# Two-layer trunk: forgetting attention, retention and squared-ReLU feed-forward

A Trainium2 kernel in Tile, and a series of changes to it. Each change is traced through the code, then its result is given.

Each of two layers opens three SBUF pools in turn beside the lasting pools `cp`, `act` and `wp`. The first projects values, forget logits and the retention heads from `xT`; the second runs attention over eight heads in 32 steps, where `front` makes scores and softmax, `back` transposes the probabilities and `values` multiplies them by the value rows; the third does the output projection, layer norms and feed-forward. TensorE multiplies mostly float32r high and low parts, most of them made by `split` on ScalarE and VectorE, and `fill` and `need` interleave the later query and key projections with attention. Queries, keys and values pass through the DRAM tiles `q_d`, `k_d` and `v_d`. Tiles of one tag share a fixed number of slots, and semaphores derived from each tile's reads and writes order the engines.

## The inputs

The reference program's inputs, by name, type and shape:

~~~text
x: float32 [1, 1024, 1024]
w_in: float32 [2, 1024, 3592]
w_out: float32 [2, 1024, 1024]
w_ff1: float32 [2, 1024, 4096]
w_ff2: float32 [2, 4096, 1024]
ln1_g: float32 [2, 1024]
ln1_b: float32 [2, 1024]
ln2_g: float32 [2, 1024]
ln2_b: float32 [2, 1024]
b_forget: float32 [2, 8]
ret_gn_g: float32 [2, 4, 128]
~~~

## The kernel

This version passes the check below.

~~~python
from contextlib import ExitStack
import numpy as np
import concourse.bass as bass
import concourse.tile as tile
from concourse import mybir
from concourse._compat import with_exitstack
F32 = mybir.dt.float32
F32R = mybir.dt.float32r
BF16 = mybir.dt.bfloat16
AF = mybir.ActivationFunctionType
ALU = mybir.AluOpType
PSUM = bass.MemoryType.PSUM
DRAM = bass.MemoryType.DRAM
P = 128
S = 1024
D = 1024
L = 2
FH, FD = 8, 64
RH, RD = 4, 128
NT = S // P
C_FQ, C_FK, C_FV = 0, 512, 1024
C_RQ, C_RK, C_RV, C_RG = 1544, 2056, 2568, 3080
ALPHA = (2 * L) ** 0.25
EPS = 1e-5
NEG = -1.0e30
BIG = 3.0e38
NM = 32
CHUNKS = [[2 * c, 2 * c + 1] for c in range(14)] + [[28, 29, 30, 31]]
CUT1 = 0
CUT2 = 0
CUT_FROM = 5
LN_LAG = 1
TR_LAG = 2
ACT_SLOTS = 11
RING = 4
AHEAD = 2
SC_BUFS = 4
PT_BUFS = 3
DEPTH = 1
LAG = 2
FILL = (18, 18, 18, 18, 18, 18, 4, 4)
QK_STEPS = 36
def _consts():
    half = RD // 2
    inv = np.float32(10000.0) ** (-np.arange(half, dtype=np.float32) / np.float32(half))
    ang = np.arange(S, dtype=np.float32)[:, None] * inv.astype(np.float32)[None, :]
    rope = np.stack([np.cos(ang), np.sin(ang)], axis=1).astype(np.float32)
    eye = np.eye(P, dtype=np.float32)
    j, i = np.meshgrid(np.arange(P), np.arange(P), indexing="ij")
    keep = (j <= i).astype(np.float32)
    neg = np.where(i <= j, 0.0, NEG).astype(np.float32)
    tok = np.arange(S, dtype=np.float64)
    gam = 1.0 - 2.0 ** (-5.0 - np.arange(RH, dtype=np.float64))
    gq = gam[None, :] ** (tok[:, None] - S / 2)
    gk = gam[None, :] ** (S / 2 - tok[:, None]) * RD**-0.5
    def cols(g):
        return g.astype(np.float32).reshape(NT, P, RH).transpose(1, 0, 2).reshape(P, NT * RH)
    cst = np.concatenate([eye, keep, keep, neg, cols(gq), cols(gk)], axis=1)
    return np.ascontiguousarray(cst), np.ascontiguousarray(rope)
@with_exitstack
def hybrid_trunk(ctx: ExitStack, tc, x, w_in, w_out, w_ff1, w_ff2, ln1_g, ln1_b, ln2_g, ln2_b,
                 b_forget, ret_gn_g, cst_d, rope_d, out):
    nc = tc.nc
    A, V, G, PE, SP = nc.scalar, nc.vector, nc.gpsimd, nc.tensor, nc.sync
    cp = ctx.enter_context(tc.tile_pool(name="cp", bufs=1))
    act = ctx.enter_context(tc.tile_pool(name="act", bufs=ACT_SLOTS))
    wp = ctx.enter_context(tc.tile_pool(name="wp", bufs=RING))
    dp = ctx.enter_context(tc.tile_pool(name="dp", bufs=1, space=DRAM))
    ps_mm = ctx.enter_context(tc.tile_pool(name="psmm", bufs=2, space=PSUM))
    ps_qk = ctx.enter_context(tc.tile_pool(name="psqk", bufs=2, space=PSUM))
    ps_tr = ctx.enter_context(tc.tile_pool(name="pstr", bufs=2, space=PSUM))
    ps_pv = ctx.enter_context(tc.tile_pool(name="pspv", bufs=2, space=PSUM))
    cst = cp.tile([P, 576], F32, tag="cst", name="cst")
    SP.dma_start(cst, cst_d)
    ident = cst[:, 0:128]
    keep2 = cst[:, 128:384]
    gq = cst[:, 512:544]
    gk = cst[:, 544:576]
    ibf = cp.tile([P, P], BF16, tag="ibf", name="ibf")
    V.tensor_copy(ibf, ident)
    mbf = cp.tile([P, P], BF16, tag="mbf", name="mbf")
    V.tensor_copy(mbf, cst[:, 384:512])
    half = cp.tile([P, 2], F32, tag="half", name="half")
    V.memset(half, -0.5)
    ones = cp.tile([FH, 512], F32, tag="ones", name="ones")
    V.memset(ones, 1.0)
    q_d = dp.tile([FH, 2, FD, S], F32R, tag="q_d", name="q_d")
    k_d = dp.tile([FH, 2, FD, S], F32R, tag="k_d", name="k_d")
    v_d = dp.tile([S, FH, 2, FD], F32R, tag="v_d", name="v_d")
    c_d = dp.tile([FH, S], F32, tag="c_d", name="c_d")
    r_d = dp.tile([S, RH * RD], F32, tag="r_d", name="r_d")
    x_d = dp.tile([S, D], F32, tag="x_d", name="x_d")
    uid = [0]
    def nm(s):
        uid[0] += 1
        return f"{s}_{uid[0]}"
    rot = [0]
    def bank():
        rot[0] += 1
        if rot[0] % 2:
            return ps_mm.tile([P, 512], F32, tag="mm", name=nm("mm"))
        return ps_qk.tile([P, 512], F32, tag="qk", name=nm("qk"))
    waiting = []
    def defer(n, fn):
        waiting.append([n, fn])
    def tick():
        now = []
        for it in waiting:
            it[0] -= 1
            if it[0] <= 0:
                now.append(it)
        for it in now:
            waiting.remove(it)
        for it in now:
            it[1]()
    def settle():
        while waiting:
            tick()
    def split(hi, lo, src, scale=1.0):
        if scale == 1.0:
            A.copy(hi, src)
            V.tensor_tensor(lo, src, hi.bitcast(F32), op=ALU.subtract)
        else:
            A.mul(hi, src, scale)
            V.scalar_tensor_tensor(lo, src, scale, hi.bitcast(F32), op0=ALU.mult, op1=ALU.subtract)
    specs, order = {}, []
    def spec(key, ap):
        specs[key] = ap
        order.append(key)
    for l in range(L):
        wi = w_in[l].rearrange("(k p) c -> p k c", p=P)
        wo = w_out[l].rearrange("(k p) c -> p k c", p=P)
        w1 = w_ff1[l].rearrange("(k p) c -> p k c", p=P)
        def block(name, c0, n):
            for g in range(2):
                spec((l, name, g), wi[:, 4 * g : 4 * g + 4, c0 : c0 + n])
        block("va", C_FV, 256)
        block("vb", C_FV + 256, 264)
        for r in range(2):
            for name, c0 in (("rq", C_RQ), ("rk", C_RK), ("rg", C_RG), ("rv", C_RV)):
                block((name, r), c0 + 256 * r, 256)
        for p in range(FH // 2):
            for name, c0 in (("fq", C_FQ), ("fk", C_FK)):
                spec((l, name, p), wi[:, :, c0 + 128 * p : c0 + 128 * p + 128])
        for dq in range(4):
            for g in (1, 0):
                spec((l, "wo", dq, g), wo[:, 4 * g : 4 * g + 4, 256 * dq : 256 * dq + 256])
        for i, c in enumerate(CHUNKS):
            for cc in CHUNKS[0:2] if i == 0 else CHUNKS[i + 1 : i + 2]:
                for m in cc:
                    spec((l, "w1", m), w1[:, :, P * m : P * m + P])
            for m in c:
                spec((l, "w2", m), w_ff2[l][P * m : P * m + P, :].unsqueeze(1))
    place = {k: n for n, k in enumerate(order)}
    loaded, emitted = {}, [0]
    def load_next():
        key = order[emitted[0]]
        emitted[0] += 1
        src = specs[key]
        _, kk, cc = src.shape
        st = wp.tile([P, kk, cc], F32, tag="wst", name=nm("wst"), bufs=2)
        SP.dma_start(st, src)
        hi = wp.tile([P, kk, cc], F32R, tag="whi", name=nm("whi"))
        lo = wp.tile([P, kk, cc], F32R, tag="wlo", name=nm("wlo"))
        split(hi, lo, st)
        loaded[key] = (hi, lo)
    def weight(*key):
        while emitted[0] < min(len(order), place[key] + 1 + AHEAD):
            load_next()
        return loaded.pop(key)
    def mm3(ps, lhs, rhs, ks, first=True, last=True):
        n = len(ks)
        for i, k in enumerate(ks):
            for j, (a, b) in enumerate(((1, 0), (0, 1), (0, 0))):
                PE.matmul(ps, lhs(a, k), rhs(b, k), start=first and i == 0 and j == 0,
                          stop=last and i == n - 1 and j == 2)
    class Tokens:
        def __init__(self, pool, tag):
            self.t = {}
            self.pool, self.tag = pool, tag
        def tile(self, part, g, h):
            key = (part, g, h)
            if key not in self.t:
                self.t[key] = self.pool.tile([P, 4, 512], F32R, tag=self.tag, name=nm(self.tag))
            return self.t[key]
        def at(self, part, k, t0, n):
            t = self.t[(part, k // 4, t0 // 512)]
            return t[:, k % 4, t0 % 512 : t0 % 512 + n]
    def transpose_in(dst, src, tt, groups=2):
        for g in range(groups):
            tr = ps_tr.tile([P, 4, P], F32, tag="tr", name=nm("tr"))
            for j in range(4):
                PE.transpose(tr[:, j, :], src[:, (4 * g + j) * P : (4 * g + j + 1) * P], ident)
            o = (tt % 4) * P
            split(dst.tile(0, g, tt // 4)[:, :, o : o + P], dst.tile(1, g, tt // 4)[:, :, o : o + P], tr)
    def rstd_of(pool, mv, n):
        sd = pool.tile([P, n], F32, tag="sd", name=nm("sd"), bufs=2)
        G.tensor_scalar(sd, mv[:, :, 1], EPS, 1.0, op0=ALU.add, op1=ALU.mult)
        rs = pool.tile([P, n], F32, tag="rs", name=nm("rs"), bufs=2)
        G.tensor_tensor(rs, sd, half[:, 0:n], op=ALU.pow)
        nb = pool.tile([P, n], F32, tag="nb", name=nm("nb"), bufs=2)
        V.scalar_tensor_tensor(nb, mv[:, :, 0], -1.0, rs, op0=ALU.mult, op1=ALU.mult)
        return rs, nb
    def layernorm(pool, z, st, g, b, cut=0):
        mv = pool.tile([P, 1, 2], F32, tag="mv", name=nm("mv"), bufs=2)
        V.bn_aggr(mv[:, 0, :], st)
        rs, nb = rstd_of(pool, mv, 1)
        A.activation(z, z, AF.Identity, bias=nb, scale=rs)
        V.tensor_tensor(z, z, g, op=ALU.mult)
        if cut:
            V.tensor_tensor(z[:, 0:cut], z[:, 0:cut], b[:, 0:cut], op=ALU.add)
        G.tensor_tensor(z[:, cut:D], z[:, cut:D], b[:, cut:D], op=ALU.add)
    def rows(ap, n):
        return ap.partition_broadcast(n)
    def project_values(l, xT, pool, prepare):
        wv = [weight(l, "va", g) for g in range(2)]
        def store(ps, t0, nt, h0):
            vt = pool.tile([P, nt, 4, 2, FD], F32R, tag="vt", name=nm("vt"), bufs=2)
            src = ps.rearrange("p (a b d) -> p a b d", b=2, d=FD)
            v4 = vt.rearrange("p t (a b) s d -> p (t a) (b s) d", b=2)
            split(v4[:, :, 0:4:3, :], v4[:, :, 1:3, :], src)
            dst = v_d[t0 * P : (t0 + nt) * P, h0 : h0 + 4, :, :]
            SP.dma_start(dst.rearrange("(t p) h s d -> p t (h s d)", p=P).bitcast(F32),
                         vt.rearrange("p t h s d -> p t (h s d)").bitcast(F32))
        for tp in range(NT // 2):
            prepare(tp + 1)
            ps = bank()
            for j in range(2):
                mm3(ps[:, 256 * j : 256 * j + 256], lambda a, k: xT.at(a, k, (2 * tp + j) * P, P),
                    lambda b, k: wv[k // 4][b][:, k % 4, :], range(8))
            store(ps, 2 * tp, 2, 0)
            tick()
        wv = [weight(l, "vb", g) for g in range(2)]
        bf = pool.tile([P, FH], F32, tag="bf", name=nm("bf"), bufs=1)
        SP.dma_start(bf, rows(b_forget[l], P))
        z = pool.tile([P, NT, FH], F32, tag="z", name=nm("z"), bufs=1)
        for tt in range(NT):
            ps = bank()
            mm3(ps[:, 0:264], lambda a, k: xT.at(a, k, tt * P, P), lambda b, k: wv[k // 4][b][:, k % 4, :], range(8))
            store(ps[:, 0:256], tt, 1, 4)
            V.tensor_tensor(z[:, tt, :], ps[:, 256:264], bf, op=ALU.add)
        return z
    def forget_sums(z, pool):
        zf = z.rearrange("p t h -> p (t h)")
        n = NT * FH
        def t(name):
            return pool.tile([P, n], F32, tag=name, name=nm(name), bufs=1)
        na, e, u, d, ru, ln, sp = (t(s) for s in ("f_na", "f_e", "f_u", "f_d", "f_ru", "f_ln", "f_sp"))
        V.scalar_tensor_tensor(na, zf, -1.0, zf, op0=ALU.mult, op1=ALU.min)
        A.activation(e, na, AF.Exp)
        V.tensor_scalar(u, e, 1.0, None, op0=ALU.add)
        V.scalar_tensor_tensor(d, u, -1.0, e, op0=ALU.add, op1=ALU.subtract)
        V.reciprocal(ru, u)
        A.activation(ln, u, AF.Ln)
        V.tensor_tensor(d, d, ru, op=ALU.mult)
        V.tensor_tensor(ln, ln, d, op=ALU.subtract)
        V.scalar_tensor_tensor(sp, zf, 0.0, ln, op0=ALU.min, op1=ALU.subtract)
        sums = pool.tile([FH, S], F32, tag="f_c", name=nm("f_c"), bufs=1)
        def finish():
            for g in range(2):
                tr = ps_tr.tile([FH, 512], F32, tag="tr", name=nm("tr"))
                for j in range(4):
                    tt = 4 * g + j
                    PE.transpose(tr[:, j * P : (j + 1) * P], sp[:, tt * FH : (tt + 1) * FH], ident)
                V.tensor_tensor_scan(sums[:, 512 * g : 512 * g + 512], ones, tr,
                                     0.0 if g == 0 else sums[:, 511:512], op0=ALU.mult, op1=ALU.subtract)
            SP.dma_start(c_d, sums)
        defer(2, finish)
    def retention(l, r, xT, pool, cos, sin, gn):
        def project(name):
            w = [weight(l, (name, r), g) for g in range(2)]
            for tp in range(NT // 2):
                ps = bank()
                for j in range(2):
                    mm3(ps[:, 256 * j : 256 * j + 256], lambda a, k: xT.at(a, k, (2 * tp + j) * P, P),
                        lambda b, k: w[k // 4][b][:, k % 4, :], range(8))
                yield tp, ps
                tick()
        def rotate(name, gt, natural):
            trans = []
            def turn(nat):
                tr = ps_tr.tile([P, 2, 2, P], F32, tag="tr", name=nm("tr"))
                for h in range(2):
                    for j in range(2):
                        PE.transpose(tr[:, h, j, :], nat[:, j, h].rearrange("p a d -> p (a d)"), ident)
                tq = pool.tile([P, 2, 2, P], F32, tag="t" + name, name=nm("t" + name), bufs=4)
                A.copy(tq, tr)
                trans.append(tq)
            for tp, ps in project(name):
                p4 = ps.rearrange("p (t h a d) -> p t h a d", t=2, h=2, a=2)
                ra = pool.tile([P, 2, 2, 2, 64], F32, tag="ra", name=nm("ra"), bufs=2)
                rb = pool.tile([P, 2, 2, 2, 64], F32, tag="rb", name=nm("rb"), bufs=2)
                for j in range(2):
                    tt = 2 * tp + j
                    for h in range(2):
                        sc = gt[:, tt * RH + 2 * r + h : tt * RH + 2 * r + h + 1]
                        for o, tab in ((ra, cos), (rb, sin)):
                            V.scalar_tensor_tensor(o[:, j, h], p4[:, j, h], sc,
                                                   tab[:, tt, :].unsqueeze(1).broadcast_to([P, 2, 64]),
                                                   op0=ALU.mult, op1=ALU.mult)
                nat = pool.tile([P, 2, 2, 2, 64], F32, tag="n" + name, name=nm("n" + name), bufs=4 if natural is not None else 2)
                for j in range(2):
                    G.tensor_tensor(nat[:, j, :, 0, :], ra[:, j, :, 0, :], rb[:, j, :, 1, :], op=ALU.subtract)
                    G.tensor_tensor(nat[:, j, :, 1, :], ra[:, j, :, 1, :], rb[:, j, :, 0, :], op=ALU.add)
                if natural is not None:
                    natural.append(nat)
                defer(2, lambda nat=nat: turn(nat))
            return trans
        qT = rotate("rq", gq, None)
        kn = []
        kT = rotate("rk", gk, kn)
        gates = []
        for tp, ps in project("rg"):
            gt = pool.tile([P, 2, 256], F32, tag="gt", name=nm("gt"), bufs=4)
            A.activation(gt.rearrange("p a b -> p (a b)"), ps, AF.Silu)
            for j in range(2):
                G.tensor_tensor(gt[:, j, :], gt[:, j, :], gn[:, 256 * r : 256 * r + 256], op=ALU.mult)
            gates.append(gt)
        states = {}
        def scores(tp, j, vt):
            tt = 2 * tp + j
            pa = ps_tr.tile([P, 512], F32, tag="tr", name=nm("tr"))
            for h in range(2):
                PE.matmul(pa[:, h * P : h * P + P], kT[tp][:, h, j, :], qT[tp][:, h, j, :], start=True, stop=True)
            if tt < NT - 1:
                for h in range(2):
                    PE.matmul(pa[:, 256 + h * P : 256 + h * P + P], kn[tp][:, j, h].rearrange("p a d -> p (a d)"),
                              vt[:, j, h, :], start=True, stop=True)
            inner = pool.tile([P, 256], F32, tag="inner", name=nm("inner"), bufs=2)
            V.tensor_tensor(inner, pa[:, 0:256], keep2, op=ALU.mult)
            if tt < NT - 1:
                states[tt + 1] = pool.tile([P, 256], F32, tag="state", name=nm("state"), bufs=3)
                if tt == 0:
                    V.tensor_copy(states[1], pa[:, 256:512])
                else:
                    V.tensor_tensor(states[tt + 1], states[tt], pa[:, 256:512], op=ALU.add)
            return inner
        def outputs(tp, j, vt, inner):
            tt = 2 * tp + j
            po = ps_pv.tile([P, 512], F32, tag="pv", name=nm("pv"))
            for h in range(2):
                hs = slice(h * P, h * P + P)
                PE.matmul(po[:, hs], inner[:, hs], vt[:, j, h, :], start=True, stop=tt == 0)
                if tt > 0:
                    PE.matmul(po[:, hs], qT[tp][:, h, j, :], states[tt][:, hs], start=False, stop=True)
            st = pool.tile([P, 2, 6], F32, tag="rst", name=nm("rst"), bufs=2)
            mv = pool.tile([P, 2, 2], F32, tag="rmv", name=nm("rmv"), bufs=2)
            for h in range(2):
                V.bn_stats(st[:, h, :], po[:, h * P : h * P + P])
                V.bn_aggr(mv[:, h, :], st[:, h, :])
            rs, nb = rstd_of(pool, mv, 2)
            on = pool.tile([P, 256], F32, tag="on", name=nm("on"), bufs=2)
            for h in range(2):
                hs = slice(h * P, h * P + P)
                A.activation(on[:, hs], po[:, hs], AF.Identity, bias=nb[:, h : h + 1], scale=rs[:, h : h + 1])
            G.tensor_tensor(on, on, gates[tp][:, j, :], op=ALU.mult)
            SP.dma_start(r_d[tt * P : tt * P + P, 256 * r : 256 * r + 256], on)
        def core(tp, vt):
            inner = [scores(tp, j, vt) for j in range(2)]
            defer(1, lambda: [outputs(tp, j, vt, inner[j]) for j in range(2)])
        for tp, ps in project("rv"):
            vt = pool.tile([P, 2, 2, P], F32, tag="rvt", name=nm("rvt"), bufs=3)
            A.copy(vt.rearrange("p a b c -> p (a b c)"), ps)
            defer(2, lambda tp=tp, vt=vt: core(tp, vt))
    def project_qk(l, p, xT):
        for name, dst, scale in (("fq", q_d, FD**-0.5), ("fk", k_d, 1.0)):
            w = weight(l, name, p)
            for hf in range(2):
                ps = ps_mm.tile([P, 512], F32, tag="mm", name=nm("mm"))
                for k in range(8):
                    mm3(ps, lambda a, k: w[a][:, k, :], lambda b, k: xT.at(b, k, 512 * hf, 512), [k], k == 0, k == 7)
                    yield
                ev = wp.tile([P, 2, 512], F32R, tag="ev", name=nm("ev"), bufs=1)
                split(ev[:, 0, :], ev[:, 1, :], ps, scale)
                for a in range(2):
                    SP.dma_start(dst[2 * p + a, :, :, 512 * hf : 512 * hf + 512].rearrange("s d n -> d s n").bitcast(F32),
                                 ev[64 * a : 64 * a + 64].bitcast(F32))
                tick()
                yield
    def ret_transposes(mr, pool):
        for tt in range(NT):
            t = pool.tile([P, RH * RD], F32, tag="rl", name=nm("rl"), bufs=1)
            SP.dma_start(t, r_d[tt * P : tt * P + P, :])
            transpose_in(mr, t, tt, groups=1)
            yield
    def attention(pool, mixes, fill, need):
        pv, heads, pvq = {}, {}, []
        def load(h):
            if h % 2 == 0:
                need(h // 2)
            qs = pool.tile([P, S], F32R, tag="qs", name=nm("qs"), bufs=2)
            SP.dma_start(qs.bitcast(F32), q_d[h].rearrange("s d n -> (s d) n").bitcast(F32))
            ks = []
            for part in range(2):
                kt = pool.tile([P, S], F32R, tag=f"ks{part}", name=nm("ks"), bufs=2)
                for a in range(2):
                    SP.dma_start(kt[64 * a : 64 * a + 64].bitcast(F32), k_d[h, part].bitcast(F32))
                ks.append(kt)
            vp = pool.tile([P, NT, P], F32R, tag="vp", name=nm("vp"), bufs=2)
            SP.dma_start(vp.bitcast(F32), v_d[:, h].rearrange("(t p) s d -> p t (s d)", p=P).bitcast(F32))
            ncb = pool.tile([P, S], F32, tag="ncb", name=nm("ncb"), bufs=1)
            SP.dma_start(ncb, rows(c_d[h], P))
            ref = pool.tile([P, 4], F32, tag="ref", name=nm("ref"), bufs=2)
            G.tensor_scalar(ref, ncb.rearrange("p (a b) -> p a b", b=256)[:, :, 0], -1.0, 1.0, op0=ALU.mult, op1=ALU.mult)
            heads[h] = (qs, ks, ncb, ref, vp)
        def front(h, qq):
            if h not in heads:
                load(h)
            qs, ks, ncb, ref, _ = heads[h]
            n = 256 * (qq + 1)
            rel = pool.tile([P, S], F32, tag="rel", name=nm("rel"), bufs=2)
            G.tensor_scalar(rel[:, 0:n], ncb[:, 0:n], ref[:, qq : qq + 1], 1.0, op0=ALU.add, op1=ALU.mult)
            probs = []
            for rb in (2 * qq, 2 * qq + 1):
                ne = (rb + 1) * P
                sc = pool.tile([P, S], F32, tag="sc", name=nm("sc"), bufs=SC_BUFS)
                mx = None
                for c0 in range(0, n, 512):
                    w = min(512, n - c0)
                    we = min(w, ne - c0)
                    ps = ps_qk.tile([P, 512], F32, tag="qk", name=nm("qk"))
                    last = c0 + w == n
                    for part in range(2):
                        PE.matmul(ps[:, 0:w], qs[:, rb * P : rb * P + P], ks[part][:, c0 : c0 + w],
                                  start=part == 0, stop=part == 1 and not last)
                    if last:
                        o = rb * P - c0
                        PE.matmul(ps[:, o : o + P], ibf, mbf, start=False, stop=True)
                    m2 = pool.tile([P, 1], F32, tag="mx", name=nm("mx"), bufs=6)
                    V.tensor_tensor_reduce(out=sc[:, c0 : c0 + we], in0=ps[:, 0:we], in1=rel[:, c0 : c0 + we], scale=-1.0,
                                           scalar=BIG if mx is None else mx, op0=ALU.add, op1=ALU.min, accum_out=m2)
                    mx = m2
                sm = pool.tile([P, 1], F32, tag="sm", name=nm("sm"), bufs=4)
                A.activation(sc[:, 0:ne], sc[:, 0:ne], AF.Exp, bias=mx, scale=-1.0, accum_out=sm)
                ri = pool.tile([P, 1], F32, tag="ri", name=nm("ri"), bufs=4)
                V.reciprocal(ri, sm)
                G.tensor_scalar(sc[:, 0:ne], sc[:, 0:ne], ri, 1.0, op0=ALU.mult, op1=ALU.mult)
                probs.append(sc)
            return probs
        def back(h, qq, probs):
            for jp in range(qq + 1):
                diag = jp == qq
                tr = ps_tr.tile([P, 4, P], F32, tag="tr", name=nm("tr"))
                js = (2 * jp + 1, 2 * jp) if diag else (2 * jp, 2 * jp + 1)
                for i, j in enumerate(js):
                    for rb in range(2):
                        if diag and i == 0 and rb == 0:
                            continue
                        PE.transpose(tr[:, 2 * i + rb, :], probs[rb][:, j * P : j * P + P], ident)
                pt = [pool.tile([P, 4, P], F32R, tag=f"pt{a}", name=nm("pt"), bufs=PT_BUFS) for a in range(2)]
                f = 1 if diag else 0
                if diag:
                    for a in range(2):
                        G.memset(pt[a][:, 0, :].bitcast(F32), 0.0)
                split(pt[0][:, f:4, :], pt[1][:, f:4, :], tr[:, f:4, :])
                pvq.append((h, qq, jp, js, pt))
                if len(pvq) > LAG:
                    values(*pvq.pop(0))
        def values(h, qq, jp, js, pt):
            p, e = h // 2, h % 2
            diag = jp == qq
            hq = qq // 2
            if (h, hq) not in pv:
                pv[(h, hq)] = ps_pv.tile([P, 512], F32, tag="pv", name=nm("pv"))
            ob = pv[(h, hq)]
            vp = heads[h][4]
            for i, j in enumerate(js):
                for b in range(2):
                    PE.matmul(ob[:, (qq % 2) * 256 : (qq % 2) * 256 + 256], vp[:, j, :], pt[b][:, 2 * i : 2 * i + 2, :],
                              start=qq % 2 == 0 and jp == 0 and i == 0 and b == 0,
                              stop=qq % 2 == 1 and diag and i == 1 and b == 1)
            if qq % 2 == 1 and diag:
                if p not in mixes:
                    mixes[p] = act.tile([P, 2, S], F32R, tag="act", name=nm("mix"))
                m = mixes[p]
                own = slice(64 * e, 64 * e + 64)
                oth = slice(64 - 64 * e, 128 - 64 * e)
                hs = slice(512 * hq, 512 * hq + 512)
                ot = pool.tile([P, 512], F32, tag="ot", name=nm("ot"), bufs=2)
                A.copy(ot, ob)
                ox = pool.tile([P, 512], F32, tag="ox", name=nm("ox"), bufs=2)
                SP.dma_start(ox[own], ot[oth])
                V.tensor_tensor(ot[own], ot[own], ox[own], op=ALU.add)
                split(m[own, 0, hs], m[own, 1, hs], ot[own])
        steps = [(h, qq) for h in range(FH) for qq in range(4)]
        pend = []
        for st in steps:
            pend.append((st, front(*st)))
            fill(*st)
            if len(pend) > DEPTH:
                (h, qq), probs = pend.pop(0)
                back(h, qq, probs)
        for (h, qq), probs in pend:
            back(h, qq, probs)
        while pvq:
            values(*pvq.pop(0))
    def layer(l, xT, nxt):
        src = x if l == 0 else x_d
        with tc.tile_pool(name=f"p1_{l}", bufs=1) as pool:
            cos = pool.tile([P, NT, 64], F32, tag="cos", name=nm("cos"))
            sin = pool.tile([P, NT, 64], F32, tag="sin", name=nm("sin"))
            rp = rope_d.rearrange("(t p) s d -> p t s d", p=P)
            gn = pool.tile([P, RH * RD], F32, tag="gn", name=nm("gn"))
            staged = {}
            def fetch(tp):
                xs = act.tile([P, 2, D], F32, tag="act", name=nm("xs"))
                for j in range(2):
                    SP.dma_start(xs[:, j, :], x[(2 * tp + j) * P : (2 * tp + j + 1) * P, :])
                staged[tp] = xs
            def prepare(tp):
                if l == 0 and tp < NT // 2:
                    for j in range(2):
                        transpose_in(xT, staged[tp][:, j, :], 2 * tp + j)
            if l == 0:
                fetch(0)
                load_next()
                load_next()
                for tp in range(1, NT // 2):
                    fetch(tp)
                prepare(0)
            SP.dma_start(cos, rp[:, :, 0, :])
            SP.dma_start(sin, rp[:, :, 1, :])
            SP.dma_start(gn, rows(ret_gn_g[l].rearrange("h d -> (h d)"), P))
            z = project_values(l, xT, pool, prepare)
            forget_sums(z, pool)
            for r in range(2):
                retention(l, r, xT, pool, cos, sin, gn)
            for _ in project_qk(l, 0, xT):
                pass
            settle()
        mix = {}
        mr = Tokens(act, "act")
        with tc.tile_pool(name=f"p2_{l}", bufs=1) as pool:
            def rest():
                for p in range(1, FH // 2):
                    yield from project_qk(l, p, xT)
                yield from ret_transposes(mr, pool)
            work = rest()
            done = [0, 0.0]
            def fill(h, qq):
                done[1] += FILL[h] * (qq + 1) / 10
                while done[0] < done[1]:
                    done[0] += 1
                    next(work, None)
            def need(p):
                while done[0] < QK_STEPS * p:
                    done[0] += 1
                    next(work, None)
            attention(pool, mix, fill, need)
            for _ in work:
                pass
        def mixed(part, c, t0, n):
            if c < 4:
                return mix[c][:, part, t0 : t0 + n]
            return mr.at(part, c - 4, t0, n)
        with tc.tile_pool(name=f"p3_{l}", bufs=1) as pool:
            acc = []
            for tp in range(NT // 2):
                if tp == 0:
                    a = pool.tile([P, 2, D], F32, tag="acc", name=nm("acc"))
                else:
                    a = act.tile([P, 2, D], F32, tag="act", name=nm("acc"))
                for j in range(2):
                    SP.dma_start(a[:, j, :], src[(2 * tp + j) * P : (2 * tp + j + 1) * P, :])
                acc.append(a)
            lg = pool.tile([P, D], F32, tag="lg", name=nm("lg"))
            lb = pool.tile([P, D], F32, tag="lb", name=nm("lb"))
            SP.dma_start(lg, rows(ln1_g[l], P))
            SP.dma_start(lb, rows(ln1_b[l], P))
            x1T = Tokens(pool, "x1T")
            for part in range(2):
                for g in range(2):
                    for hf in range(2):
                        x1T.t[(part, g, hf)] = pool.tile([P, 4, 512], F32R, tag="x1T", name=nm("x1T"), bufs=8)
            stats = pool.tile([P, NT, 2, 6], F32, tag="stats", name=nm("stats"))
            for dq in range(4):
                w = {g: weight(l, "wo", dq, g) for g in (1, 0)}
                for tp in range(NT // 2):
                    ps = bank()
                    for j in range(2):
                        mm3(ps[:, 256 * j : 256 * j + 256], lambda a, c: mixed(a, c, (2 * tp + j) * P, P),
                            lambda b, c: w[c // 4][b][:, c % 4, :], [4, 5, 6, 7, 0, 1, 2, 3])
                    zz = acc[tp][:, :, 256 * dq : 256 * dq + 256]
                    V.scalar_tensor_tensor(zz, zz, ALPHA, ps.rearrange("p (j n) -> p j n", j=2), op0=ALU.mult, op1=ALU.add)
                    if dq % 2 == 1:
                        for j in range(2):
                            V.bn_stats(stats[:, 2 * tp + j, dq // 2, :], acc[tp][:, j, 512 * (dq // 2) : 512 * (dq // 2) + 512])
                    if dq == 3:
                        for j in range(2):
                            tt = 2 * tp + j
                            zt = acc[tp][:, j, :]
                            defer(LN_LAG, lambda zt=zt, tt=tt: (
                                layernorm(pool, zt, stats[:, tt], lg, lb, CUT1),
                                defer(TR_LAG, lambda: transpose_in(x1T, zt, tt))))
                        tick()
            lg2 = pool.tile([P, D], F32, tag="lg", name=nm("lg"))
            lb2 = pool.tile([P, D], F32, tag="lb", name=nm("lb"))
            SP.dma_start(lg2, rows(ln2_g[l], P))
            SP.dma_start(lb2, rows(ln2_b[l], P))
            stats2 = pool.tile([P, NT, 2, 6], F32, tag="stats2", name=nm("stats2"))
            ws, hid = {}, {}
            def ff1(m, hf):
                if hf == 0:
                    ws[m] = weight(l, "w1", m)
                    hid[m] = act.tile([P, 2, S], F32R, tag="act", name=nm("hid"))
                w = ws[m]
                hs = slice(512 * hf, 512 * hf + 512)
                ps = bank()
                mm3(ps, lambda a, k: w[a][:, k, :], lambda b, k: x1T.at(b, k, 512 * hf, 512), range(8))
                r = pool.tile([P, 512], F32, tag="relu", name=nm("relu"), bufs=1)
                A.activation(r, ps, AF.Relu)
                A.activation(hid[m][:, 0, hs], r, AF.Square)
                G.tensor_tensor(r, r, r, op=ALU.mult)
                V.tensor_tensor(hid[m][:, 1, hs], r, hid[m][:, 0, hs].bitcast(F32), op=ALU.subtract)
                tick()
            def ff2(ms):
                w = {m: weight(l, "w2", m) for m in ms}
                final = ms[-1] == NM - 1
                for tt in range(NT):
                    z = acc[tt // 2][:, tt % 2, :]
                    for dh in range(2):
                        ds_ = slice(512 * dh, 512 * dh + 512)
                        ps = bank()
                        mm3(ps, lambda a, f: hid[f][:, a, tt * P : tt * P + P], lambda b, f: w[f][b][:, 0, ds_], ms)
                        if ms[0] == 0:
                            V.scalar_tensor_tensor(z[:, ds_], z[:, ds_], ALPHA, ps, op0=ALU.mult, op1=ALU.add)
                        else:
                            V.tensor_tensor(z[:, ds_], z[:, ds_], ps, op=ALU.add)
                        if final:
                            V.bn_stats(stats2[:, tt, dh, :], z[:, ds_])
                    if final:
                        def end(z=z, tt=tt):
                            layernorm(pool, z, stats2[:, tt], lg2, lb2, CUT2 if tt < CUT_FROM or nxt is not None else 512)
                            if nxt is None:
                                SP.dma_start(out[tt * P : tt * P + P, :], z)
                            else:
                                SP.dma_start(x_d[tt * P : tt * P + P, :], z)
                                defer(TR_LAG, lambda: transpose_in(nxt, z, tt))
                        defer(LN_LAG, end)
                        tick()
                if final and nxt is None:
                    settle()
            for hf in range(2):
                for c in CHUNKS[0:2]:
                    for m in c:
                        ff1(m, hf)
                if hf == 0:
                    settle()
            for i, c in enumerate(CHUNKS):
                if i > 0 and i + 1 < len(CHUNKS):
                    for m in CHUNKS[i + 1]:
                        for hf in range(2):
                            ff1(m, hf)
                ff2(c)
    xT = Tokens(act, "act")
    for l in range(L):
        nxt = Tokens(act, "act") if l + 1 < L else None
        layer(l, xT, nxt)
        xT = nxt
_INS = ['x', 'w_in', 'w_out', 'w_ff1', 'w_ff2', 'ln1_g', 'ln1_b', 'ln2_g', 'ln2_b', 'b_forget', 'ret_gn_g']
def kernel(**inputs):
    import concourse.bacc as _bacc
    from concourse.bass_utils import run_bass_kernel_spmd as _run
    nc = _bacc.Bacc("TRN2", target_bir_lowering=False, num_devices=1, dynamic_dma_scratch_size=1024)
    arrays, args = {}, []
    def put(name, a):
        arrays[name] = a
        args.append(nc.dram_tensor(name, a.shape, mybir.dt.from_np(a.dtype), kind="ExternalInput").ap())
    for name in _INS:
        a = np.ascontiguousarray(inputs[name])
        put(f"in_{name}_dram", a[0] if name == 'x' else a)
    cst, rope = _consts()
    put("cst_dram", cst)
    put("rope_dram", rope)
    args.append(nc.dram_tensor("out_0_dram", (S, D), F32, kind="ExternalOutput").ap())
    with tile.TileContext(nc) as tc:
        hybrid_trunk(tc, *args)
    r = _run(nc, [arrays], core_ids=[0])
    return r.results[0]["out_0_dram"].reshape(1, S, D)
~~~

## The check

Each version is built for the chip and then run in the instruction-level simulator with its race detector on. The run must end, and the outputs must be finite and agree with the reference within bounds. A version can fail by a data race (a PSUM bank conflict among them), a semaphore race, a deadlock, NaN or inf, wrong values, a read of memory that it has not written, or a refusal by the build. The simulator fills memory that was never written with NaN and refuses most reads of bytes that still belong to an earlier tile. Tile gives a tile its slot at its first write; tiles of one tag take their slots in the order in which the code first writes them, while other ready work may be reordered; a deadlock over slots is found when the kernel is built.

## Change 1, to the kernel above

~~~diff
--- before.py
+++ after.py
@@ -28,16 +28,18 @@
 CHUNKS = [[2 * c, 2 * c + 1] for c in range(14)] + [[28, 29, 30, 31]]
 CUT1 = 0
 CUT2 = 0
-CUT_FROM = 5
+CUT_FROM = 6
 LN_LAG = 1
+FAST = 1
 TR_LAG = 2
+SPAN = 1.5
 ACT_SLOTS = 11
 RING = 4
 AHEAD = 2
 SC_BUFS = 4
 PT_BUFS = 3
-DEPTH = 1
-LAG = 2
+DEPTH = 2
+LAG = 3
 FILL = (18, 18, 18, 18, 18, 18, 4, 4)
 QK_STEPS = 36
 def _consts():
~~~

The edit raises `DEPTH` to 2, `LAG` to 3 and `CUT_FROM` to 6, and defines two constants, `FAST` and `SPAN`, that nothing reads. Two things are to be checked: whether the four `sc` slots can always be released when three `front` calls precede the first `back`, and whether the three slots of `pt0` and `pt1` can always be released with `pvq` holding one more entry.

Each `front` writes two `sc` tiles, and `SC_BUFS = 4`. With `DEPTH = 2`, `front` of step n precedes `back` of step n-2 in the code, so steps n-2 and n-1 own all four slots and step n's first `V.tensor_tensor_reduce` waits. The remaining readers of step n-2's tiles are the transposes in its `back`, which need those tiles and a `tr` slot. No `front` writes tag `tr`, and the `transpose_in` calls that `fill` may place before this `back` read `rl` and wait for no `sc` slot, so the transposes are free to run during the wait and release two slots.

`PT_BUFS = 3`, and `values` is called once `pvq` holds four entries. The fourth `split` into `pt0` and `pt1` therefore waits for the first pair, whose reader is that `values`. It needs the pair, `vp` and a `pv` bank, none produced by the waiting `split`, so its matmuls run and release the pair. Stalled `tr` slots drain behind it.

`CUT_FROM = 6` only moves token tile 5's first 512 bias columns from `V` to `G` in the last layer. Nothing reads `FAST` or `SPAN`.

Verdict: it passes the check.

Result: the version passed the check.

## Change 2, to the kernel above

~~~diff
--- before.py
+++ after.py
@@ -38,8 +38,7 @@
 PT_BUFS = 3
 DEPTH = 1
 LAG = 2
-FILL = (18, 18, 18, 18, 18, 18, 4, 4)
-QK_STEPS = 36
+FILL = (16, 16, 16, 16, 16, 16, 8, 8)
 def _consts():
     half = RD // 2
     inv = np.float32(10000.0) ** (-np.arange(half, dtype=np.float32) / np.float32(half))
@@ -383,11 +382,9 @@
             SP.dma_start(t, r_d[tt * P : tt * P + P, :])
             transpose_in(mr, t, tt, groups=1)
             yield
-    def attention(pool, mixes, fill, need):
+    def attention(pool, mixes, fill):
         pv, heads, pvq = {}, {}, []
         def load(h):
-            if h % 2 == 0:
-                need(h // 2)
             qs = pool.tile([P, S], F32R, tag="qs", name=nm("qs"), bufs=2)
             SP.dma_start(qs.bitcast(F32), q_d[h].rearrange("s d n -> (s d) n").bitcast(F32))
             ks = []
@@ -542,11 +539,7 @@
                 while done[0] < done[1]:
                     done[0] += 1
                     next(work, None)
-            def need(p):
-                while done[0] < QK_STEPS * p:
-                    done[0] += 1
-                    next(work, None)
-            attention(pool, mix, fill, need)
+            attention(pool, mix, fill)
             for _ in work:
                 pass
         def mixed(part, c, t0, n):
~~~

The edit changes `FILL` to 16 for six heads and 8 for two, and removes `need` and `QK_STEPS`, so `fill` alone paces `project_qk` during attention. Two things are to be checked: whether `project_qk` has written all of a head's `q_d` and `k_d` before `load` reads them, and whether `xT` frees `act` slots in time for the last `mixes` tile and the `mr` tiles.

`project_qk` yields nine times for each name and half, the ninth after the stores, so a pair `p` takes 36 steps: 18 for `fq`, then 18 for `fk`. `fill` grants 16 × (1 + 2 + 3 + 4) / 10 = 16 steps per head, and `front(2, 0)` calls `load(2)` before head 2's first `fill`. Heads 0 and 1 have then granted 32 steps.

After 32 steps `q_d[2]` is complete, and `fk` has stored `hf` 0 at step 27. Its `hf` 1 stands five steps into nine; even one more step would not reach its store. `load(2)` thus issues `SP.dma_start(kt[64 * a : 64 * a + 64].bitcast(F32), k_d[h, part].bitcast(F32))` while columns 512 to 1023 of `k_d[2]` have never been written. In layer 0 half of each row is NaN.

At the second place, `mixes[3]` is first written after 104 steps, past step 98, the last read of the four `hf` 0 tiles of `xT`. The `mr` tiles begin at step 109, so `act` slots are free in time. The read of `k_d[2]` is what breaks.

Verdict: it produces NaN or inf.

Result: the version produced NaN or inf.

~~~text
NonfiniteError: k_d_89 has 32768 nan elements, 50%
~~~

## Change 3, to the kernel above

~~~diff
--- before.py
+++ after.py
@@ -216,9 +216,8 @@
         wv = [weight(l, "va", g) for g in range(2)]
         def store(ps, t0, nt, h0):
             vt = pool.tile([P, nt, 4, 2, FD], F32R, tag="vt", name=nm("vt"), bufs=2)
-            src = ps.rearrange("p (a b d) -> p a b d", b=2, d=FD)
-            v4 = vt.rearrange("p t (a b) s d -> p (t a) (b s) d", b=2)
-            split(v4[:, :, 0:4:3, :], v4[:, :, 1:3, :], src)
+            src = ps.rearrange("p (t h d) -> p t h d", t=nt, h=4)
+            split(vt[:, :, :, 0, :], vt[:, :, :, 1, :], src)
             dst = v_d[t0 * P : (t0 + nt) * P, h0 : h0 + 4, :, :]
             SP.dma_start(dst.rearrange("(t p) h s d -> p t (h s d)", p=P).bitcast(F32),
                          vt.rearrange("p t h s d -> p t (h s d)").bitcast(F32))
~~~

The edit makes `store` write the high part of every value head to index 0 of `vt` and the low part to index 1, where odd heads had the two swapped. Two things are to be checked: whether `values` gives the same sum whichever half of `vp` holds the high part, and whether the new `src` view pairs each PSUM column with its token tile and head in `vt`.

`load` views `v_d[:, h]` as `p t (s d)`, so `vp[:, j, :]` holds index 0 in columns 0 to 63 and index 1 in columns 64 to 127. As the stationary operand it puts index 0's product in partitions 0 to 63 of `ob` and index 1's in 64 to 127, each summed over both `pt[b]`. `SP.dma_start(ox[own], ot[oth])` then brings the other half across, and `ot[own]` becomes the sum of both. For an odd head `own` now holds the low part's product and `oth` the high part's; addition of the two gives the same value in either arrangement.

In the first loop of `project_values`, `ps[:, 256 * j : 256 * j + 256]` is token tile 2·tp + j, with four heads of 64 columns. Column 256t + 64h + d is what `p (t h d) -> p t h d` with `t=nt, h=4` names, and 2 × 4 × 64 = 512 fills the bank. The second loop passes `ps[:, 0:256]` with `nt` 1, which is 1 × 4 × 64. The two slices of `vt` together write every element before the DMA reads it.

Verdict: it passes the check.

Result: the version passed the check.

## Change 4, on top of change 3

~~~diff
--- before.py
+++ after.py
@@ -82,7 +82,7 @@
     V.tensor_copy(mbf, cst[:, 384:512])
     half = cp.tile([P, 2], F32, tag="half", name="half")
     V.memset(half, -0.5)
-    ones = cp.tile([FH, 512], F32, tag="ones", name="ones")
+    ones = cp.tile([FH, S], F32, tag="ones", name="ones")
     V.memset(ones, 1.0)
     q_d = dp.tile([FH, 2, FD, S], F32R, tag="q_d", name="q_d")
     k_d = dp.tile([FH, 2, FD, S], F32R, tag="k_d", name="k_d")
@@ -261,7 +261,7 @@
                 for j in range(4):
                     tt = 4 * g + j
                     PE.transpose(tr[:, j * P : (j + 1) * P], sp[:, tt * FH : (tt + 1) * FH], ident)
-                V.tensor_tensor_scan(sums[:, 512 * g : 512 * g + 512], ones, tr,
+                V.tensor_tensor_scan(sums[:, 512 * g : 512 * g + 512], ones[:, 0:512], tr,
                                      0.0 if g == 0 else sums[:, 511:512], op0=ALU.mult, op1=ALU.subtract)
             SP.dma_start(c_d, sums)
         defer(2, finish)
~~~

The edit widens the constant tile `ones` from 512 to `S` columns and passes its first 512 columns to the scan in `forget_sums`. Two things are to be checked: whether the larger `ones` still leaves SBUF room for every pool open beside `cp`, and whether `ones[:, 0:512]` is fully written and matches the shape of `tr` and of the `sums` slice in each scan.

Slots are rounded up to 32 bytes, and a tile of eight partitions reserves its bytes in all 128. `ones` grows from 2,048 to 4,096 bytes, so `cp` takes 2,304 + 256 + 256 + 32 + 4,096 = 6,944. With `act` at 90,112 and `wp` at 46,336 that is 143,392. The Trainium skill's page on SBUF gives 229,376 bytes per partition less the DMA scratch, here `dynamic_dma_scratch_size=1024`, so at most 84,960 remain.

The first layer pool needs 79,264 and the attention pool 84,480; both fit. In the third, `x1T` takes 65,536, `acc` 8,192, `lg` and `lb` 8,192, `relu` 2,048, `stats` and `stats2` 768, and two slots each of `mv`, `sd`, `rs` and `nb` 256. These make 84,992, which is at least 32 bytes more than remains.

The scan itself is well formed: `V.memset(ones, 1.0)` writes all `S` columns, and `ones[:, 0:512]`, `tr` and `sums[:, 512 * g : 512 * g + 512]` are each 8 by 512. The pool `p3_0` has no room.

Verdict: the build refuses it.

Result: the version was refused by the build.

~~~text
ValueError: Not enough space for pool "p3_0" with 83 kb per partition, max_allocated=0 in MemoryType.SB. There was 82.8125 kb per partition left
  Pool allocated at kernel.py:555
  line 676, in kernel: hybrid_trunk(tc, *args)
~~~
